# A change to a kernel

A Trainium2 kernel in raw Bass. Each change is traced through the code before it is run; then its result is given, and at the end why.

## The inputs

From the reference program:

~~~python
D_MODEL = 1024
BATCH = 1
SEQ = 512
DEPTH = 4
N_MIXERS = 3
EXPAND = 2
D_INNER = EXPAND * D_MODEL
CONF_KERNEL = 31
SHORT_KERNEL = 3
FOX_HEADS = 16
FOX_HEAD_DIM = D_INNER // FOX_HEADS
Q_BLOCK = 128
NORM_EPS = 1e-6
N_A = (DEPTH + 2) // 3
N_B = (DEPTH + 1) // 3
N_C = DEPTH // 3
DEPTH_2 = 1
HEAD_DIM = 64
N_HEADS_A = 8
N_IDX_HEADS = 8
IDX_DIM = 32
TOPK_TOKENS = 256
N_HEADS_B = 8
N_KV_GROUPS_B = 2
HEADS_PER_GROUP = N_HEADS_B // N_KV_GROUPS_B
CMP_BLOCK = 32
CMP_STRIDE = 16
CMP_HIDDEN = 128
SLC_BLOCK = 64
N_SLC_BLOCKS = 16
WINDOW = 512
FORCED_SCORE = 1.0e4
N_BUCKETS = 32
MAX_DISTANCE = 128
D_FF = 4 * D_MODEL
Q_BLOCK_A = 128
Q_BLOCK_B = 64
EPS = 1e-6
W_QA = N_HEADS_A * HEAD_DIM
W_KA = HEAD_DIM
W_VA = HEAD_DIM
W_QI = N_IDX_HEADS * IDX_DIM
W_KI = IDX_DIM
W_WI = N_IDX_HEADS
W_QB = N_HEADS_B * HEAD_DIM
W_KVB = 6 * N_KV_GROUPS_B * HEAD_DIM
W_GB = 3 * N_HEADS_B
W_GATE = 2 * D_MODEL
_drawn_inputs = setup_inputs
def setup_inputs(seed=0):
    out = dict(first_inputs(seed))
    for name, value in second_inputs(seed + 1).items():
        if name != "x":
            out[name + "_2"] = value
    return out
def setup_inputs(seed=0):
    import zlib
    import numpy as np
    out = dict(_drawn_inputs(seed))
    spreads = {}
    factors = {'a_conv_b': 3.935,
     'a_ln_b': 7.112,
     'b_q_norm': 3.692,
     'b_k_norm': 4.119,
     'norm_mix_2': 5.909,
     'cmp_pe_k_2': 8.0,
     'cmp_pe_v_2': 4.081,
     'norm_mlp_2': 3.504,
     'norm_final_2': 2.719}
    for name, (base, spread) in spreads.items():
        noise = np.random.default_rng([zlib.crc32(name.encode()), seed]).standard_normal(out[name].shape)
        drawn = base * np.exp(spread * noise) if base else spread * noise
        out[name] = __import__('jax').numpy.asarray(drawn.astype(out[name].dtype))
    for name, factor in factors.items():
        out[name] = (out[name] * factor).astype(out[name].dtype)
    return out
~~~

## The kernel

This version passes the check below. Parts that the changes do not touch are left out, as marked.

~~~python
from contextlib import ExitStack
import numpy as np
import concourse.bass as bass
from concourse import mybir
ALU = mybir.AluOpType
ACT = mybir.ActivationFunctionType
F32 = mybir.dt.float32
F32R = mybir.dt.float32r
P = 128
T = 512
NB = T // P
D = 1024
KD = D // P
E = 2048
KE = E // P
EPS = 1e-6
NEG = -1e30
TAPS = 31
PAD = TAPS - 1
UW = T + PAD
BUCKET_AT = list(range(17)) + [19, 21, 24, 27, 31, 35, 40, 46, 52, 59, 67, 77, 87, 99, 113]
NDIST = T + P
# ... lines 23 to 25 left out
        self.sem, self.n, self.at = sem, 0, {}
# ... lines 27 to 29 left out
    def then_inc(self, signal, *key, by=1):
        if self.ins is not None:
            self.ins.then_inc(signal.sem, by)
            return
        assert key not in signal.at, key
        signal.n += by
        signal.at[key] = signal.n
class Engine:
    def __init__(self, e):
        self.e, self.seen = e, {}
    def wait_ge(self, signal, *key):
        if self.e is not None and self.seen.get(signal, 0) < signal.at[key]:
            self.seen[signal] = signal.at[key]
            self.e.wait_ge(signal.sem, signal.at[key])
    def mm(self, o, l, r, first, last):
        return Op(None if self.e is None else self.e.matmul(o, l, r, start=first, stop=last, skip_group_check=True))
    def turn(self, o, i, identity):
        return Op(None if self.e is None else self.e.transpose(o, i, identity))
    def act(self, o, i, f, **kw):
        return Op(None if self.e is None else self.e.activation(o, i, f, **kw))
    def tt(self, o, a, b, op):
        return Op(None if self.e is None else self.e.tensor_tensor(o, a, b, op))
    def ts(self, o, a, s1, s2, op0, op1=None):
        if op1 is None:
            return Op(None if self.e is None else self.e.tensor_scalar(o, a, s1, None, op0))
        return Op(None if self.e is None else self.e.tensor_scalar(o, a, s1, s2, op0, op1))
    def stt(self, o, a, s, b, op0, op1):
        return Op(None if self.e is None else self.e.scalar_tensor_tensor(o, a, s, b, op0, op1))
    def copy(self, o, i):
        return Op(None if self.e is None else self.e.tensor_copy(o, i))
# ... lines 60 to 76 left out
    def ttr(self, o, a, b, scale, start, op0, op1, acc):
        return Op(None if self.e is None else self.e.tensor_tensor_reduce(o, a, b, scale, start, op0, op1, acc))
    def dma_add(self, o, i):
# ... lines 80 to 89 stand in the diff
            return ctx.enter_context(nc.sbuf_tensor(name, [P, cols], dt))
        signals = {}
        def sig(name):
            if name not in signals:
                signals[name] = Signal(ctx.enter_context(nc.semaphore(name)))
            return signals[name]
        X = sb("X", KD * T)
        WR = sb("WR", 2 * 2048)
# ... lines 98 to 101 left out
        identr = sb("identr", P, F32R)
        caus = sb("caus", P, F32R)
        MR = sb("MR", 1280, F32R)
        ident = sb("ident", P)
# ... lines 106 to 115 stand in the diff
        DG = sb("DG", 2 * T)
        AR = sb("AR", 21600)
        banks = [ctx.enter_context(nc.psum_tensor(f"ps{i}", [P, T], F32)) for i in range(8)]
        def t3(ap, a):
            return ap.rearrange("p (a b) -> p a b", a=a)
        def xs(k):
            return X[:, k * T:(k + 1) * T]
        def ar(o, n=T):
            return AR[:, o:o + n]
# ... lines 125 to 131 left out
        def small(n, *key):
            if key not in small_of:
                if small_at[0] + n > 512:
                    small_at[0] = 0
# ... lines 136 to 156 stand in the diff
            specs.append(("in", w, runs, used))
        def pairs(w, p, nk):
            for k in range(0, nk, 2):
                specs.append(("out", w, k, (p_mm, p, k + 1) if k < nk - 2 else (p_out, p, 7)))
        def wide(w, c0, used):
            specs.append(("wide", w, c0, used))
        def deep(w, k0, *c0, used):
# ... lines 164 to 220 left out
        def chunk_width(i):
            kind, _, what, _ = specs[i]
# ... lines 223 to 227 left out
        def raw_slot(i):
            return WR[:, slot_of(i) * 2048:(slot_of(i) + 1) * 2048]
        def two_runs(i):
            return specs[i][0] == "in" and [n for _, n in specs[i][2]] == [P, P]
        def halves(tile, i):
            kind, width = specs[i][0], chunk_width(i)
            t = tile[:, (i % 2) * 2048:(i % 2 + 1) * 2048] if tile is not WR else raw_slot(i)
            if kind == "deep":
                t = t.rearrange("p (k c) -> p k c", k=4)
                return [t[:, 0:2, 0:width], t[:, 2:4, 0:width]]
            if two_runs(i):
                return [t[:, n * 1024:(n + 1) * 1024].rearrange("p (k c) -> p k c", k=8) for n in range(2)]
            if kind == "in":
                t = t.rearrange("p (k c) -> p k c", k=8)
                return [t[:, :, 0:width]] if width <= 128 else [t[:, :, 0:128], t[:, :, 128:width]]
            t = t.rearrange("p (k c) -> p k c", k=2 if kind == "out" else 4)
            return [t[:, 0, :], t[:, 1, :]] if kind == "out" else [t[:, :, 0:256], t[:, :, 256:512]]
        w_landed = [sig("w_landed0"), sig("w_landed1")]
# ... lines 246 to 249 left out
        def wait_low(eng, i, n):
            if summed(i, n):
# ... lines 252 to 261 stand in the diff
                    wait_low(sp, before[-1], n)
# ... lines 263 to 285 stand in the diff
                    if n not in which:
                        continue
                    act.wait_ge(w_landed[i % 2], i, -1)
                    if i >= 2:
                        act.wait_ge(*(first_free[i - 2] if n == 0 and i - 2 in first_free and (two_runs(i) or specs[i][0] == "out") else specs[i - 2][3]))
                    act.act(h, r, ACT.Copy).then_inc(w_hi, i, n)
                    if summed(i, n):
                        act.act(halves(WL, i)[n], r, ACT.Copy, scale=-1.0).then_inc(w_hi, i, n, "low")
        def split_lo(pool, i, which=(0, 1)):
# ... lines 295 to 331 left out
        def gemm(pe, i, half, o, gen, last=None):
# ... lines 333 to 386 left out
        X_BANK = [7, 4, 5, 6, 3, 2, 1, 0]
        BY_SCALAR = 6
        def wait_x(eng, m, k):
            if m == 0:
                eng.wait_ge(*((sq_made, "x", k) if k < BY_SCALAR else (x0, k)))
            else:
                eng.wait_ge(x_new, (2, 5)[m - 1], k)
# ... lines 394 to 420 left out
        def mean_square_vector(dve, m):
            if m:
                dve.wait_ge(sq_summed, m)
            else:
                dve.wait_ge(x0, "sum", NB - 1)
            rsqrt_vector(dve, ("ms", m), banks[0 if m < 2 else 4][:, 0:NB] if m else small(NB, "x_sum"), NB, 1.0 / D)
            return small(NB, ("ms", m), 6)
        n_m = sig("n_m")
# ... lines 429 to 438 stand in the diff
            for k in range(0, KD, 2):
# ... lines 440 to 464 left out
        def scale_scalar(act, gen, g, squares, k):
            p = BEFORE[gen]
            nk = TILES[p]
            act.wait_ge(x_new, p, k)
            if k < 6:
                act.wait_ge(p_mm, p, nk - 8 + k)
            else:
                act.wait_ge(p_out, p, 7)
            act.act(hs(HH, k), xs(k), ACT.Copy, scale=g[:, k:k + 1]).then_inc(hh, gen, k)
            act.wait_ge(p_lop, p, nk - 2)
            act.wait_ge(p_lov, p, nk - 1)
            act.act(squares[k], xs(k), ACT.Square).then_inc(sq_row, gen, k)
# ... lines 477 to 555 left out
        def parts_scalar(act, p, first, src, wait_h_free, ready, done=0):
# ... lines 557 to 566 left out
        def parts_gpsimd(pool, p, first, src, ready, begin=(0, 2, 4)):
# ... lines 568 to 576 left out
        def part_low(eng, p, k, src):
            eng.wait_ge(p_hi, p, k)
            eng.tt(hs(HL, k % 8), src, hs(HH, k % 8), ALU.subtract).then_inc(low_part(p, k), p, k)
        def add_x(dve, p, n):
            dve.wait_ge(p_out, p, n)
            dve.tt(xs(n), xs(n), banks[n][:, :], ALU.add).then_inc(x_new, p, n)
        def scaled_vector(dve, p, gen, g):
            for n in range(8):
                add_x(dve, p, n)
                if 1 <= n < 6:
                    scale_vector(dve, gen, g, n - 1)
# ... lines 588 to 598 stand in the diff
        SM0 = HT[:, 0:P]
        scratch = nc.dram_tensor("bias_by_distance", (16, NDIST), F32).ap()
        x_landed = [x_in, sig("s_gin")]
        v_landed = sig("stored")
        def setup_sync(sp):
# ... lines 604 to 622 stand in the diff
        def setup_gpsimd(pool):
            pool.memset(ident[:, :], 0.0).then_inc(consts, "ident0")
# ... lines 625 to 627 left out
            pool.select(ident[:, :], ALU.not_equal, 1.0, [[-1, P]], 1).then_inc(consts, "ident")
            pool.select(SM0, ALU.is_ge, NEG, [[-1, P]], 1).then_inc(consts, "mask")
            pool.wait_ge(consts, "mask")
            pool.copy(identr[:, :], ident[:, :]).then_inc(consts, "identr")
            pool.copy(caus[:, :], SM0).then_inc(consts, "caus")
            split_lo(pool, 0, (0,))
        def setup_tensor(pe):
            pe.wait_ge(consts, "ident")
            for tb in range(NB):
                pe.wait_ge(x_landed[tb // 2], "x")
                for k in range(KD):
                    op = pe.turn(banks[X_BANK[k]][:, tb * P:(tb + 1) * P], XIN[:, tb * D + k * P:tb * D + (k + 1) * P],
# ... lines 640 to 661 stand in the diff
        def setup_vector(dve):
            dve.memset(TABLE[32:33, :], NEG).then_inc(tab_neg)
            dve.wait_ge(consts, "ident")
            sums = small(NB, "x_sum")
            for tb in range(NB):
                dve.wait_ge(x_landed[tb // 2], "x")
                row = XIN[:, tb * D:(tb + 1) * D]
                dve.ttr(SQUARED[tb], row, row, 1.0, 0.0, ALU.mult, ALU.add, sums[:, tb:tb + 1]).then_inc(x0, "sum", tb)
        def rest_of_x_vector(dve):
# ... lines 671 to 686 stand in the diff
        def setup_scalar(act):
            act.wait_ge(consts, "ones")
            act.act(small(1, "table"), ones[:, 0:1], ACT.Sqrt)
            rsqrt_scalar(act, ("ms", 0), NB)
            for k in range(BY_SCALAR):
                act.wait_ge(xt_made, k)
# ... lines 693 to 704 stand in the diff
        U = [ar(i * UW, UW) for i in range(KE)]
        AZ = [ar(KE * UW + i * T) for i in range(KE)]
        A0 = KE * (UW + T)
        SIG = [ar(A0 + i * T) for i in range(2)]
        ACC = [ar(A0 + (2 + i) * T) for i in range(2)]
        PROD = [ar(A0 + (4 + i) * T) for i in range(4)] + SQS + DGS[:1]
# ... lines 711 to 725 stand in the diff
                rest = slot == 2 * KE
                at = {"begin": [], "tap": [], "evac": [], "start": [], "add": [], "turn": []}
                lately = slot >= KE and plan[-1]["turn"]
# ... lines 729 to 738 left out
                def begin():
                    i = CHAIN[begun]
                    free = begun < 4 or emptied.get(CHAIN[begun - 4], slot) < slot
                    return i if free and i + (i >= 2) <= slot else None
                while begun < len(CHAIN) and begin() is not None:
# ... lines 744 to 750 stand in the diff
                        i = two[n % len(two)]
                        at["tap"].append((i, taps[i].pop(0)))
                        if not taps[i]:
                            ended[i] = slot
                for i in POOLED:
# ... lines 756 to 762 stand in the diff
                        i = two[n % len(two)]
                        at["add"].append((i, adds[i].pop(0)))
# ... lines 765 to 770 left out
        PLAN, LATE_EVAC, LATE_TURN = conv_plan()
# ... lines 772 to 774 left out
        TURN_BANK = {i: 3 for at in PLAN for i in at["turn"]}
        TURNS = [i for at in PLAN for i in at["turn"]] + LATE_TURN
        TURN_BANK.update(zip(TURNS[-2:], (2, 6)))
# ... lines 778 to 784 stand in the diff
            return ACC[POOLED.index(i) % 2]
        def wait_conv(eng, j, i):
            if i in POOL_TAPS:
                eng.wait_ge(a_add, j, i, ADDS[max(n for n, (m, k) in enumerate(ADDS) if m == i)][1])
            else:
                eng.wait_ge(a_ev, j, i)
        def wait_chain_bank(eng, j, i):
            n = CHAIN.index(i)
            if n >= 4:
                eng.wait_ge(a_ev, j, CHAIN[n - 4])
            elif j:
# ... lines 796 to 802 stand in the diff
            wait_conv(pe, j, i)
            n, b = TURNS.index(i), banks[TURN_BANK[i]]
# ... lines 805 to 838 left out
        def first_slot_tensor(pe, j):
# ... lines 840 to 860 left out
# ... lines 861 to 867 stand in the diff
                    op = add(1, wl, HH, k, True)
                op.then_inc(a_val, j, 0)
        def layer_a_tensor(pe, j):
# ... lines 871 to 874 left out
# ... lines 875 to 881 stand in the diff
                    if slot >= 2:
                        pe.wait_ge(a_u, j, slot - 2)
# ... lines 884 to 889 left out
                elif slot < 2 * KE - Z_LATE:
# ... lines 891 to 896 stand in the diff
                turn_u(pe, j, i)
            wait_chain_bank(pe, j, CHAIN[-1])
            for i in CHAIN[-4:]:
                pe.wait_ge(a_ev, j, i)
# ... lines 901 to 905 left out
        def layer_a_vector(dve, j):
            r = mean_square_vector(dve, j)
# ... lines 908 to 919 stand in the diff
                    dve.wait_ge(a_val, j, slot)
                    dve.tt(U[slot][:, PAD:], banks[(2 * slot + 1) % 3][:, :], SIG[slot % 2], ALU.mult).then_inc(
                        a_u, j, slot)
                some, turned = PLAN[slot]["tap"], PLAN[slot]["turn"] if slot < 2 * KE else []
                for n, (i, k) in enumerate(some):
# ... lines 925 to 927 left out
                    b = chain_bank(i)[:, :]
# ... lines 929 to 935 stand in the diff
                    for m in turned:
                        moments(dve, j, m)
            for i in PLAN[2 * KE]["turn"] + LATE_TURN:
# ... lines 939 to 958 left out
            for i in range(KE + 2):
# ... lines 960 to 965 left out
                if 1 <= i <= KE:
                    u = U[i - 1][:, PAD:]
                    dve.wait_ge(a_silu, j, i - 1)
                    dve.wait_ge(a_zs, j, i - 1)
                    dve.tt(u, u, AZ[i - 1], ALU.mult).then_inc(a_out, j, i - 1)
                if 1 <= i < KE:
# ... lines 972 to 989 stand in the diff
                act.wait_ge(consts, "a_pads", j)
                if POOLED.index(i) >= 2:
# ... lines 992 to 998 stand in the diff
            for i, k in some:
                if k < PAD:
# ... lines 1001 to 1007 left out
        def layer_a_scalar(act, j):
# ... lines 1009 to 1012 left out
            def silu_z(n):
# ... lines 1014 to 1016 left out
                act.act(AZ[n], banks[(2 + n) % 3][:, :], ACT.Silu).then_inc(a_zs, j, n)
            for slot in range(2 * KE + 1):
                n = PLAN[slot]["add"]
                if slot < KE:
                    split_hi(act, c0 + slot + 1, (0, 1) if slot == 0 else (1,))
                    starts_scalar(act, j, PLAN[slot])
                    products_scalar(act, j, n[:len(n) // 2])
                    act.wait_ge(a_gate, j, slot)
# ... lines 1025 to 1032 stand in the diff
                elif slot < 2 * KE - Z_LATE:
# ... lines 1034 to 1051 left out
            act.act(SIG[0], banks[4][:, :], ACT.Copy).then_inc(a_rb, j)
            act.wait_ge(dg_spread, ("lnm", j))
            act.act(SIG[1], banks[5][:, :], ACT.Copy).then_inc(a_mb, j)
# ... lines 1055 to 1061 stand in the diff
                part_scalar(act, p, i, u, lambda e, k: e.wait_ge(a_z, j, *(("last", k) if k < 7 else (KE - 1,))))
# ... lines 1063 to 1066 left out
                if i >= 5 and i % 2:
# ... lines 1068 to 1074 stand in the diff
                at_ = mine.index(k)
                if at_:
                    pool.wait_ge(a_add, j, i, mine[at_ - 1])
                else:
                    pool.wait_ge(a_prod, j, i, "start")
                acc, o = acc_of(i), U[i][:, PAD:] if k == mine[-1] else acc_of(i)
                if k < PAD:
                    pool.wait_ge(a_prod, j, i, k)
# ... lines 1083 to 1127 left out
        SQUARES = {1: [ar(16 * T + k * T) for k in range(KD)], 2: [ar((22 + k) * T) for k in range(KD)],
# ... lines 1129 to 1175 left out
        RAW, QN, KN, CB = ([ar(B1 + (2 * n + i) * T) for i in range(2)] for n in range(4))
# ... lines 1177 to 1335 left out
        def values_vector(dve, g):
            for tb in (1, 3):
# ... lines 1338 to 1340 left out
                dve.ts(BV[g % 2][:, tb * T:(tb + 1) * T], banks[tb][:, :], RT[:, tb:tb + 1], None, ALU.mult).then_inc(
                    b_vev_v, g, tb)
        def keep_vector(dve, h, half):
# ... lines 1344 to 1347 left out
                dve.wait_ge(b_cum)
# ... lines 1349 to 1355 stand in the diff
                    dve.wait_ge(b_s, h - 2, 3)
# ... lines 1357 to 1382 left out
        def layer_b_vector(dve):
# ... lines 1384 to 1428 left out
                            b_var, h, half)
# ... lines 1430 to 1436 stand in the diff
            for tb in (0, 2):
# ... lines 1438 to 1441 left out
                act.act(BV[g % 2][:, tb * T:(tb + 1) * T], banks[tb][:, :], ACT.Copy, scale=RT[:, tb:tb + 1]).then_inc(
# ... lines 1443 to 1449 left out
        def layer_b_scalar(act):
# ... lines 1451 to 1471 left out
            for h in range(18):
# ... lines 1473 to 1500 left out
                if h < 16:
# ... lines 1502 to 1508 left out
                    for half in range(2):
                        act.wait_ge(b_y, h, 0, half)
                        act.act(BY2[half], BY2[half], ACT.Exp, scale=-0.5).then_inc(b_y, h, 1, half)
# ... lines 1512 to 1518 stand in the diff
            pool.memset(TRI, 1.0).then_inc(consts, "tri0")
# ... lines 1520 to 1522 left out
            pool.copy(onesr, ones[:, :]).then_inc(consts, "onesr")
# ... lines 1524 to 1552 left out
        c_v, c_y, c_z = sig("c_v"), sig("c_y"), sig("c_z")
        CY = [ar(i * T) for i in range(KE)]
        CS = [ar((16 + i) * T) for i in range(2)]
        CZ = [ar((18 + i) * T) for i in range(2)]
        CU = [ar(20 * T + i * (T + 2), T + 2) for i in range(2)]
        def layer_c_tensor(pe):
# ... lines 1559 to 1578 left out
                    spread(pe, ("rms", 2), 1, banks[6][:, :])
# ... lines 1580 to 1586 stand in the diff
                dve.wait_ge(c_g, i, 0)
# ... lines 1588 to 1592 left out
                if i >= 2:
                    dve.wait_ge(c_y, i - 2)
# ... lines 1595 to 1619 left out
        def layer_c_scalar(act):
            for i in range(KE):
# ... lines 1622 to 1628 left out
                if i == KE - 1:
                    for k in range(6):
# ... lines 1631 to 1637 stand in the diff
                         lambda e, k: e.wait_ge(c_v, k, 7), 6)
            for k in range(KD):
                square(act, 1, k)
        def layer_c_gpsimd(pool):
            pool.wait_ge(p_out, 1, 7)
            for s in range(2):
                pool.memset(CU[s][:, 0:2], 0.0).then_inc(consts, "c_pads", s)
# ... lines 1645 to 1664 left out
        BIAS = take(8 * T)
# ... lines 1666 to 1769 left out
        BEST = best_steps(1, 2) + best_steps(3)
        def best_vector(dve, at, count, end):
            while count and at[0] < end:
                what, i, turn = BEST[at[0]]
# ... lines 1774 to 1850 left out
        def compressed_vector(dve, *blocks):
# ... lines 1852 to 1855 left out
            for i in blocks:
                c0 = 128 * i + 96
                bias = t3(BIAS, 8)[:, :, c0 - 16 * (ncmp[i] - 1):c0 + 1:16][:, :, ::-1]
# ... lines 1859 to 1927 left out
        def pair_scores_vector(dve, u, i, e):
# ... lines 1929 to 1938 left out
            bias = u.bias[e][:, 0:n][:, ::-1]
            if u.n >= 8 and i:
                dve.wait_ge(u_shp, "fill", u.n, i, e)
                bias = u.p[e][i]
# ... lines 1943 to 2184 left out
        def second_vector(dve):
# ... lines 2186 to 2276 left out
                            part_low(dve, 4, k, MIX[k])
# ... lines 2278 to 2284 stand in the diff
            split_hi(act, CS0 + 2)
# ... lines 2286 to 2346 left out
                    split_hi(act, FIRST_F - 3)
# ... lines 2348 to 2354 stand in the diff
                sp.dma(gate_rows[n], STAGE).then_inc(s_gout, n, by=16)
                if n in (9, 11, 12):
                    gates_back_sync(sp, (9, 11, 12).index(n))
            if m == 7:
                gates_back_sync(sp, 3)
        def gates_back_sync(sp, m):
            if m < 3:
                sp.wait_ge(u_w, 7, 1)
# ... lines 2363 to 2368 left out
        def table_gpsimd(pool, n, h0, first, count):
            src = bass.AP(scratch.tensor, (h0 + first) * NDIST, [[1, P], [NDIST, count], [1, T]])
# ... lines 2371 to 2454 left out
        def feed_forward_vector(dve):
# ... lines 2456 to 2466 left out
                part_low(dve, 5, k, FH[k])
# ... lines 2468 to 2474 stand in the diff
                if n % 2 == 0:
# ... lines 2476 to 2500 left out
        e_xg, e_t, e_v, e_a, stored = sig("e_xg"), sig("e_t"), sig("e_v"), sig("e_a"), sig("stored")
        XG = [ar(k * T) for k in range(KD)]
# ... lines 2503 to 2533 left out
        def sync_program(e):
            sp = Engine(e)
# ... lines 2536 to 2540 left out
            for n, (tb, q) in enumerate(DONE):
                sp.wait_ge(e_a if n % 2 else e_v, tb, q)
                sp.dma(out[0, tb * P:(tb + 1) * P, q * T:(q + 1) * T], YOUT[tb][:, q * T:(q + 1) * T]).then_inc(
                    stored, tb, q, by=16)
# ... lines 2545 to 2591 left out
        def _(eng):
            sync_program(eng)
        @block.tensor
        def _(eng):
            tensor_program(eng)
        @block.vector
        def _(eng):
            vector_program(eng)
        @block.scalar
        def _(eng):
            scalar_program(eng)
# ... lines 2603 to 2629 stand in the diff
~~~

## The check

Each version is built for the chip and then run in the instruction-level simulator with its race detector on. The run must end, and the outputs must be finite and agree with the reference within bounds. A version can fail by a data race, a semaphore race, a deadlock, NaN or inf, wrong values, a read of memory that it has not written, or a refusal by the build. The simulator fills memory that was never written with NaN and refuses most reads of bytes that still belong to an earlier tile.

## Change 1, to the kernel above

~~~diff
--- before.py
+++ after.py
@@ -80,10 +80,29 @@
         return Op(None if self.e is None else self.e.dma_start(o, i, accum_op=ALU.add))
     def dma(self, o, i):
         return Op(None if self.e is None else self.e.dma_start(o, i))
-def build_program(nc, x, a_norm, a_w_in, a_conv_w, a_conv_b, a_ln_g, a_ln_b, a_w_out, b_norm,
-                  b_w_in, b_f_bias, b_q_norm, b_k_norm, b_w_out, c_norm, c_w_in, c_conv_w, c_w_out,
-                  norm_mix, w_in, pe_k, w1_k, w2_k, pe_v, w1_v, w2_v, rel_bias, w_branch_a,
-                  w_branch_b, w_out, norm_mlp, w_mlp_in, w_mlp_out, norm_final, onehot, out):
+VECTORS = (("a_norm", 16), ("b_norm", 8), ("c_norm", 8), ("norm_mix_2", 8), ("norm_mlp_2", 8), ("norm_final_2", 8),
+           ("c_conv_w", 48), ("b_q_norm", 1), ("b_k_norm", 1), ("a_conv_b", 32), ("a_ln_g", 32), ("a_ln_b", 32),
+           ("a_conv_w", 992))
+N_EARLY = sum(n for _, n in VECTORS[:-1])
+def lay_out_vectors(inputs):
+    return np.concatenate([np.asarray(inputs[name]).reshape(n, P).T for name, n in VECTORS], axis=1)
+def lay_out_chunk(kind, w, what):
+    rows = w.reshape(-1, P, w.shape[-1]).transpose(1, 0, 2)
+    if kind == "out":
+        return rows[:, what:what + 2, :].reshape(P, 2048)
+    if kind == "wide":
+        return rows[:, :, what:what + 512].reshape(P, 2048)
+    if kind == "in" and [n for _, n in what] == [P, P]:
+        return np.concatenate([rows[:, :, c:c + P].reshape(P, 1024) for c, _ in what], axis=1)
+    runs, rows = (what, rows) if kind == "in" else (what[0], rows[:, what[1]:what[1] + 4, :])
+    chunk, o = np.zeros((P, rows.shape[1], 2048 // rows.shape[1]), np.float32), 0
+    for c, n in runs:
+        chunk[:, :, o:o + n] = rows[:, :, c:c + n]
+        o += n
+    return chunk.reshape(P, 2048)
+def build_program(nc, x, vectors, b_f_bias, pe_k, w1_k, w2_k, pe_v, w1_v, w2_v, rel_bias, onehot, out,
+                  a_w_in, a_w_out, b_w_in, b_w_out, c_w_in, c_w_out, w_in, w_branch_a, w_branch_b, w_out,
+                  w_mlp_in, w_mlp_out):
     ctx = ExitStack()
     with ctx:
         def sb(name, cols, dt=F32):
@@ -106,10 +125,9 @@
         ones = sb("ones", P)
         ST = sb("ST", 400)
         RT = sb("RT", 32)
-        VA = sb("VA", 112)
-        VB = sb("VB", 96)
+        VEC = sb("VEC", N_EARLY + 992)
         VQ = sb("VQ", 1)
-        CW = sb("CW", 2 * 496)
+        CW = VEC[:, N_EARLY:N_EARLY + 992]
         SM = sb("SM", 512)
         HT = sb("HT", 2 * T)
         SQ = sb("SQ", 2 * T)
@@ -136,21 +154,10 @@
                 small_of[key] = SM[:, small_at[0]:small_at[0] + n]
                 small_at[0] += n
             return small_of[key]
-        VA_ROWS = (("a_norm", a_norm.rearrange("a (k p) -> (a k) p", p=P), 16),
-                   ("b_norm", b_norm.rearrange("a (k p) -> (a k) p", p=P), 8),
-                   ("c_norm", c_norm.rearrange("a (k p) -> (a k) p", p=P), 8),
-                   ("norm_mix", norm_mix.rearrange("a (k p) -> (a k) p", p=P), 8),
-                   ("norm_mlp", norm_mlp.rearrange("a (k p) -> (a k) p", p=P), 8),
-                   ("norm_final", norm_final.rearrange("(k p) -> k p", p=P), 8),
-                   ("c_conv", c_conv_w.rearrange("a k (t p) -> (a k t) p", p=P), 48),
-                   ("q_norm", b_q_norm, 1), ("k_norm", b_k_norm, 1))
-        VB_ROWS = (("conv_b", a_conv_b), ("ln_g", a_ln_g), ("ln_b", a_ln_b))
-        va, vb, NVA = {}, {}, 0
-        for name, _, n in VA_ROWS:
-            va[name] = VA[:, NVA:NVA + n]
-            NVA += n
-        for n, (name, _) in enumerate(VB_ROWS):
-            vb[name] = VB[:, 32 * n:32 * n + 32]
+        vec, at = {}, 0
+        for name, n in VECTORS:
+            vec[name] = VEC[:, at:at + n]
+            at += n
         specs = []
         first_free = {}
         def cols(w, *runs, used):
@@ -252,10 +259,8 @@
                 eng.wait_ge(w_sum[i % 2][n], i)
             else:
                 eng.wait_ge(w_lo, i, n)
+        weights = nc.dram_tensor("in_weights", (len(specs), P, 2048), F32, kind="ExternalInput").ap()
         def load_chunk(sp, i):
-            kind, w, what, _ = specs[i]
-            slot = raw_slot(i)
-            src = w.rearrange("(k p) n -> p k n", p=P)
             before = [m for m in range(max(0, i - 9), i) if slot_of(m) == slot_of(i)]
             if before:
                 for n in range(len(halves(WR, before[-1]))):
@@ -263,23 +268,10 @@
             if i == C_BR + 1:
                 sp.wait_ge(u_t, 11, 0, 1)
                 sp.wait_ge(s_gout, 13)
-            if kind in ("in", "deep"):
-                dst = slot.rearrange("p (k c) -> p k c", k=8 if kind == "in" else 4)
-                runs = what if kind == "in" else what[0]
-                if kind == "deep":
-                    src = src[:, what[1]:what[1] + 4, :]
-                o = 0
-                for n, (c0, width) in enumerate(runs):
-                    to = halves(WR, i)[n] if two_runs(i) else dst[:, :, o:o + width]
-                    sp.dma(to, src[:, :, c0:c0 + width]).then_inc(
-                        w_landed[i % 2], i, n - len(runs), by=16)
-                    o += width
-            elif kind == "out":
-                sp.dma(slot.rearrange("p (k c) -> p k c", k=2), src[:, what:what + 2, :]).then_inc(
-                    w_landed[i % 2], i, -1, by=16)
-            else:
-                sp.dma(slot.rearrange("p (k c) -> p k c", k=4), src[:, :, what:what + 512]).then_inc(
-                    w_landed[i % 2], i, -1, by=16)
+            parts = 2 if two_runs(i) else 1
+            for n in range(parts):
+                cut = slice(2048 * n // parts, 2048 * (n + 1) // parts)
+                sp.dma(raw_slot(i)[:, cut], weights[i][:, cut]).then_inc(w_landed[i % 2], i, n - parts, by=16)
         def split_hi(act, i, which=(0, 1)):
             if i < len(specs):
                 for n, (r, h) in enumerate(zip(halves(WR, i), halves(WH, i))):
@@ -429,10 +421,10 @@
         def normalise_tensor(pe, j):
             spread(pe, ("norm", j), 0, banks[7][:, :])
         def normalise_vector(dve, j):
-            gen, g, bc = 3 * j, va["a_norm"][:, 8 * j:8 * j + 8], banks[7]
+            gen, g, bc = 3 * j, vec["a_norm"][:, 8 * j:8 * j + 8], banks[7]
             for k in range(KD):
                 dve.wait_ge(dg_spread, ("norm", j))
-                dve.wait_ge(vec_v, "va")
+                dve.wait_ge(v_landed, "early")
                 dve.wait_ge(consts, "caus")
                 wait_x(dve, j, k)
                 dve.stt(N_TILES[k], xs(k), g[:, k:k + 1], bc[:, :], ALU.mult, ALU.mult).then_inc(n_m, j, k)
@@ -588,11 +580,9 @@
             for k in (5, 6, 7):
                 scale_vector(dve, gen, g, k)
         x_in, small_in, consts = sig("x_in"), sig("small_in"), sig("consts")
-        xt_made, vec_turned = sig("xt_made"), sig("vec_turned")
-        vec_v, vec_a = sig("vec_v"), sig("vec_a")
+        xt_made, q_scaled = sig("xt_made"), sig("q_scaled")
         bias_mm, bias_sb, bias_out, tab_neg = sig("bias_mm"), sig("bias_sb"), sig("bias_out"), sig("tab_neg")
         XIN = ar(0, NB * D)
-        S_A, S_B, S_C = ar(4096, P), ar(4224, P), ar(4352, 8 * P)
         TABLE, ONEH = ar(5400, 16), ar(5416, NDIST)
         GD = ar(10000, NDIST)
         SQUARED = [ar(12000 + tb * D, D) for tb in range(NB)]
@@ -604,19 +594,9 @@
             for n in range(2):
                 sp.dma(t3(XIN, NB)[:, 2 * n:2 * n + 2, :],
                        x[0, 2 * n * P:2 * (n + 1) * P, :].rearrange("(b p) d -> p b d", p=P)).then_inc(x_landed[n], "x", by=16)
-            o = 0
-            for name, ap, n in VA_ROWS:
-                sp.dma(S_A[o:o + n, :], ap).then_inc(v_landed, name, by=16)
-                o += n
-            for n, (name, ap) in enumerate(VB_ROWS):
-                sp.dma(S_B[32 * n:32 * n + 32, :], ap.rearrange("a (k p) -> (a k) p", p=P)).then_inc(
-                    v_landed, name, by=16)
+            sp.dma(VEC[:, 0:N_EARLY], vectors[:, 0:N_EARLY]).then_inc(v_landed, "early", by=16)
             load_chunk(sp, 0)
-            for j in range(2):
-                rows = a_conv_w[j].rearrange("k (t p) -> (k t) p", p=P)
-                for q in range(4):
-                    sp.dma(S_C[0:124, (4 * j + q) * P:(4 * j + q + 1) * P], rows[124 * q:124 * q + 124, :]).then_inc(
-                        small_in, "conv_w", j, q, by=16)
+            sp.dma(CW, vectors[:, N_EARLY:N_EARLY + 992]).then_inc(v_landed, "taps", by=16)
             sp.dma(TABLE[0:32, :], rel_bias).then_inc(small_in, "rel_bias", by=16)
             sp.dma(ONEH[0:33, :], onehot).then_inc(small_in, "all", by=16)
             load_chunk(sp, 1)
@@ -640,22 +620,10 @@
                                  ident[:, :])
                     if tb == NB - 1:
                         op.then_inc(xt_made, k)
-            pe.wait_ge(v_landed, VB_ROWS[-1][0])
-            wait_x(pe, 0, X_BANK.index(4))
-            pe.turn(banks[4][:, 0:NVA], S_A[0:NVA, :], ident[0:NVA, 0:NVA])
-            pe.turn(banks[4][:, 128:224], S_B[0:96, :], ident[0:96, 0:96]).then_inc(vec_turned, "v")
             wait_x(pe, 0, X_BANK.index(7))
-        def vectors_tensor(pe):
-            pe.wait_ge(small_in, "all")
-            wait_x(pe, 0, X_BANK.index(6))
-            for j in range(2):
-                for q in range(4):
-                    op = pe.turn(banks[5 + j][:, q * 124:(q + 1) * 124], S_C[0:124, (4 * j + q) * P:(4 * j + q + 1) * P],
-                                 ident[0:124, 0:124])
-                op.then_inc(vec_turned, "c", j)
         def biases_tensor(pe):
             pe.wait_ge(tab_neg)
-            pe.wait_ge(vec_v, "vb")
+            pe.wait_ge(small_in, "all")
             wait_x(pe, 0, X_BANK.index(3))
             pe.mm(banks[4][0:16, :], TABLE[0:33, :], ONEH[0:33, 0:T], True, True)
             pe.mm(banks[3][0:16, 0:P], TABLE[0:33, :], ONEH[0:33, T:NDIST], True, True).then_inc(bias_mm)
@@ -671,16 +639,11 @@
             for k in range(BY_SCALAR, KD):
                 dve.wait_ge(xt_made, k)
                 dve.copy(xs(k), banks[X_BANK[k]][:, :]).then_inc(x0, k)
-        def vectors_vector(dve):
-            dve.wait_ge(vec_turned, "v")
-            dve.copy(VA[:, 0:NVA], banks[4][:, 0:NVA]).then_inc(vec_v, "va")
-            dve.copy(VB[:, 0:96], banks[4][:, 128:224]).then_inc(vec_v, "vb")
         def biases_vector(dve):
             dve.wait_ge(bias_mm)
             dve.copy(GD[0:16, 0:T], banks[4][0:16, :]).then_inc(bias_sb, 0)
             dve.copy(GD[0:16, T:NDIST], banks[3][0:16, 0:P]).then_inc(bias_sb, 1)
-            dve.wait_ge(vec_v, "va")
-            dve.ts(VQ[:, :], va["q_norm"], P ** -0.5, None, ALU.mult).then_inc(vec_v, "vq")
+            dve.ts(VQ[:, :], vec["b_q_norm"], P ** -0.5, None, ALU.mult).then_inc(q_scaled)
         def biases_gpsimd(pool):
             pool.wait_ge(bias_sb, 1)
             pool.dma(scratch, GD[0:16, :]).then_inc(bias_out, by=16)
@@ -693,12 +656,8 @@
                 act.act(xs(k), banks[X_BANK[k]][:, :], ACT.Copy).then_inc(sq_made, "x", k)
                 if k == 2:
                     split_hi(act, 0, (0,))
-        def vectors_scalar(act):
-            for j in range(2):
-                act.wait_ge(vec_turned, "c", j)
-                act.act(CW[:, j * 496:(j + 1) * 496], banks[5 + j][:, 0:496], ACT.Copy).then_inc(vec_a, j)
         a_sig, a_u, a_zs = sig("a_sig"), sig("a_u"), sig("a_zs")
-        a_init, a_tap, a_ev = (sig(n) for n in ("a_init", "a_tap", "a_ev"))
+        a_diag, a_init_p, a_init_a, a_tap, a_ev = (sig(n) for n in ("a_diag", "a_init_p", "a_init_a", "a_tap", "a_ev"))
         a_prod, a_add, a_turn, a_mom = sig("a_prod"), sig("a_add"), sig("a_turn"), sig("a_mom")
         a_agg, a_mr, a_rb, a_mb = sig("a_agg"), sig("a_mr"), sig("a_rb"), sig("a_mb")
         a_ln, a_silu, a_out = sig("a_ln"), sig("a_silu"), sig("a_out")
@@ -711,15 +670,18 @@
         RING = len(PROD)
         N_TILES = halfs(HT) + SQS + [DGS[1], PROD[2], PROD[3], DGS[0]]
         REST = DGS[1]
+        DIAG = [ar(A0 + 8 * T + i * P, P) for i in range(5)]
         MV, MRS = ST[:, 384:392], ST[:, 392:396]
         BY = MV.rearrange("p (b s) -> p s b", s=2)
-        POOL_TAPS = {0: 12, 1: 6, 3: PAD, 5: PAD, 8: PAD, 11: 14, 12: PAD}
+        POOL_TAPS = {2: PAD, 4: PAD, 7: PAD, 10: PAD, 12: 24}
         CHAIN = [i for i in range(KE) if POOL_TAPS.get(i, 0) < PAD]
+        PE_BEGINS = CHAIN[3:]
+        LAST_TAP = {i: PAD - 2 if i in PE_BEGINS else PAD - 1 for i in CHAIN}
+        BY_PE = [(i, k) for i in PE_BEGINS for k in (PAD, PAD - 1)]
         POOLED = sorted(POOL_TAPS)
-        SHARED = [i for i in POOLED if POOL_TAPS[i] < PAD]
         Z_LATE = 3
         def conv_plan():
-            taps = {i: list(range(POOL_TAPS.get(i, 0), PAD)) for i in CHAIN}
+            taps = {i: list(range(POOL_TAPS.get(i, 0), LAST_TAP[i] + 1)) for i in CHAIN}
             adds = {i: list(range(PAD)) if POOL_TAPS[i] == PAD else list(range(1, POOL_TAPS[i])) + [PAD] for i in POOLED}
             plan, begun, open_, ended, emptied, done, turned, pooled = [], 0, [], {}, {}, {}, [], []
             for slot in range(2 * KE + 1):
@@ -744,7 +706,7 @@
                     at["begin"].append(CHAIN[begun])
                     open_.append(CHAIN[begun])
                     begun += 1
-                room = PAD * KE if rest else 14 if slot < 6 else 15 - (slot % 4 == 3) if slot < KE else 7 + slot % 2
+                room = PAD * KE if rest else (15) if slot < KE else (7)
                 for n in range(room):
                     two = [i for i in open_ if taps[i]][:2]
                     if two:
@@ -756,7 +718,7 @@
                     if i < slot and i not in pooled and len([m for m in pooled if adds[m]]) < 2:
                         pooled.append(i)
                         at["start"].append(i)
-                room = PAD * KE if rest else 8 - (slot % 4 == 3) if slot < KE else 3 + (slot % 3 == 0)
+                room = PAD * KE if rest else (8) if slot < KE else (3 + slot % 2)
                 for n in range(room):
                     two = [i for i in pooled if adds[i] and (adds[i][0] < PAD or emptied.get(i, slot) < slot)]
                     if two:
@@ -778,7 +740,7 @@
         def conv_w(j, k, i):
             return CW[:, j * 496 + k * 16 + i:j * 496 + k * 16 + i + 1]
         def a_vec(name, j, i):
-            return vb[name][:, 16 * j + i:16 * j + i + 1]
+            return vec[name][:, 16 * j + i:16 * j + i + 1]
         def chain_bank(i):
             return banks[4 + CHAIN.index(i) % 4]
         def acc_of(i):
@@ -796,7 +758,6 @@
                 eng.wait_ge(x_new, 2, 4 + n)
             elif n < 3:
                 eng.wait_ge(bias_sb, 1)
-                eng.wait_ge(vec_a, 1)
             else:
                 eng.wait_ge(n_m, j, KD - 1)
         def turn_u(pe, j, i):
@@ -861,7 +822,6 @@
             if j:
                 op.then_inc(a_val, j, 0)
             else:
-                vectors_tensor(pe)
                 biases_tensor(pe)
                 wait_low(pe, c0, 1)
                 for k in range(8):
@@ -875,7 +835,6 @@
             normalise_tensor(pe, j)
             if j == 0:
                 wait_x(pe, 0, X_BANK.index(4))
-                pe.wait_ge(vec_v, "vb")
             keep_clock(pe, j, banks[1 if j else 4], 6 if j else 8)
             for slot in range(2 * KE + 1):
                 if slot < KE:
@@ -891,6 +850,14 @@
                     z_tensor(pe, j, slot - KE)
                 elif slot == 2 * KE - Z_LATE:
                     z_tensor(pe, j, KE - 3)
+                for i in PLAN[slot]["begin"]:
+                    if i in PE_BEGINS:
+                        pe.wait_ge(a_u, j, i)
+                        wait_chain_bank(pe, j, i)
+                        for k in (PAD, PAD - 1):
+                            pe.wait_ge(a_diag, j, i, k)
+                            pe.mm(chain_bank(i)[:, :], DIAG[BY_PE.index((i, k)) % 5], U[i][:, k:k + T], k == PAD,
+                                  k < PAD).then_inc(a_init_p, j, i, k)
                 for i in PLAN[slot]["turn"]:
                     turn_u(pe, j, i)
             for i in LATE_TURN:
@@ -908,12 +875,12 @@
             dve.wait_ge(rs_dve, ("ms", j), "r")
             diagonal(dve, ("norm", j), 0, r)
             if j == 0:
-                vectors_vector(dve)
                 rest_of_x_vector(dve)
             normalise_vector(dve, j)
             if j == 0:
                 biases_vector(dve)
             dve.wait_ge(consts, "a_pads", j)
+            dve.wait_ge(v_landed, "taps")
             for slot in range(2 * KE + 1):
                 if slot < KE:
                     dve.wait_ge(a_sig, j, slot)
@@ -929,7 +896,10 @@
                     if k > POOL_TAPS.get(i, 0):
                         dve.wait_ge(a_tap, j, i, k - 1)
                     else:
-                        dve.wait_ge(a_init, j, i)
+                        if i in PE_BEGINS:
+                            dve.wait_ge(a_init_p, j, i, PAD - 1)
+                        else:
+                            dve.wait_ge(a_init_a, j, i)
                         dve.wait_ge(a_u, j, i)
                     dve.stt(b, U[i][:, k:k + T], conv_w(j, k, i), b, ALU.mult, ALU.add).then_inc(a_tap, j, i, k)
                 if len(some) <= 5:
@@ -972,18 +942,26 @@
                     centre(i)
                 if i % 2 and i >= 3:
                     part_low(dve, 3 * j, i - 2, U[i - 2][:, PAD:])
-            scaled_vector(dve, 3 * j, 3 * j + 1, va["norm_mix" if j else "b_norm"])
+            scaled_vector(dve, 3 * j, 3 * j + 1, vec["norm_mix_2" if j else "b_norm"])
+        def diagonals_scalar(act, j, i):
+            for k in (PAD, PAD - 1):
+                n = BY_PE.index((i, k))
+                if n >= 5:
+                    act.wait_ge(a_init_p, j, *BY_PE[n - 5])
+                act.act(DIAG[n % 5], ident[:, :], ACT.Copy, scale=conv_w(j, k, i)).then_inc(a_diag, j, i, k)
         def evacuate_scalar(act, j, i):
-            act.wait_ge(a_tap, j, i, PAD - 1)
-            if i in SHARED and i != SHARED[0]:
-                wait_conv(act, j, SHARED[SHARED.index(i) - 1])
-            o = REST if i in SHARED else U[i][:, PAD:]
-            act.act(o, chain_bank(i)[:, :], ACT.Identity, bias=a_vec("conv_b", j, i)).then_inc(a_ev, j, i)
+            act.wait_ge(a_tap, j, i, LAST_TAP[i])
+            o = REST if i in POOL_TAPS else U[i][:, PAD:]
+            act.act(o, chain_bank(i)[:, :], ACT.Identity, bias=a_vec("a_conv_b", j, i)).then_inc(a_ev, j, i)
         def begins_scalar(act, j, at):
             for i in at["begin"]:
-                act.wait_ge(a_u, j, i)
-                wait_chain_bank(act, j, i)
-                act.act(chain_bank(i)[:, :], U[i][:, PAD:], ACT.Copy, scale=conv_w(j, PAD, i)).then_inc(a_init, j, i)
+                n = CHAIN.index(i)
+                if i not in PE_BEGINS:
+                    act.wait_ge(a_u, j, i)
+                    wait_chain_bank(act, j, i)
+                    act.act(chain_bank(i)[:, :], U[i][:, PAD:], ACT.Copy, scale=conv_w(j, PAD, i)).then_inc(a_init_a, j, i)
+                if n + 1 < len(CHAIN) and CHAIN[n + 1] in PE_BEGINS:
+                    diagonals_scalar(act, j, CHAIN[n + 1])
         def starts_scalar(act, j, at):
             for i in at["start"]:
                 act.wait_ge(a_u, j, i)
@@ -992,7 +970,7 @@
                     wait_conv(act, j, POOLED[POOLED.index(i) - 2])
                 if POOL_TAPS[i] == PAD:
                     act.act(acc_of(i), U[i][:, PAD:], ACT.Identity, scale=conv_w(j, PAD, i),
-                            bias=a_vec("conv_b", j, i)).then_inc(a_prod, j, i, "start")
+                            bias=a_vec("a_conv_b", j, i)).then_inc(a_prod, j, i, "start")
                 else:
                     act.act(acc_of(i), U[i][:, 0:T], ACT.Copy, scale=conv_w(j, 0, i)).then_inc(a_prod, j, i, "start")
         def products_scalar(act, j, some):
@@ -1025,8 +1003,7 @@
                     if slot >= 2:
                         act.wait_ge(a_u, j, slot - 2)
                     act.act(SIG[slot % 2], banks[2 * slot % 3][:, :], ACT.Sigmoid).then_inc(a_sig, j, slot)
-                    if j == 0 and slot == 0:
-                        vectors_scalar(act)
+                    act.wait_ge(v_landed, "taps")
                     split_hi(act, c0 + slot + 2, (0,))
                     begins_scalar(act, j, PLAN[slot])
                     products_scalar(act, j, n[len(n) // 2:])
@@ -1055,7 +1032,7 @@
             for i in range(KE):
                 u = U[i][:, PAD:]
                 act.wait_ge(a_ln, j, i, 1)
-                act.act(u, u, ACT.Silu, scale=a_vec("ln_g", j, i), bias=a_vec("ln_b", j, i)).then_inc(a_silu, j, i)
+                act.act(u, u, ACT.Silu, scale=a_vec("a_ln_g", j, i), bias=a_vec("a_ln_b", j, i)).then_inc(a_silu, j, i)
                 if i == 0:
                     silu_z(KE - 3)
                 act.wait_ge(a_out, j, i)
@@ -1068,7 +1045,7 @@
                     split_hi(act, c0 + KE + KE // 2 + i // 2)
             split_hi(act, c0 + KE + KE)
             for k in range(KD):
-                scale_scalar(act, 3 * j + 1, va["norm_mix" if j else "b_norm"], SQUARES[3 * j + 1], k)
+                scale_scalar(act, 3 * j + 1, vec["norm_mix_2" if j else "b_norm"], SQUARES[3 * j + 1], k)
         def conv_gpsimd(pool, j, some):
             for i, k in some:
                 mine = [m for n, m in ADDS if n == i]
@@ -1349,7 +1326,7 @@
             dve.copy(RAW[half], banks[half][:, :]).then_inc(b_raw, h, half)
         def normal_vector(dve, h):
             s = h % 2
-            for half, (o, g) in enumerate(((QN[s], VQ[:, 0:1]), (KN[s], va["k_norm"]))):
+            for half, (o, g) in enumerate(((QN[s], VQ[:, 0:1]), (KN[s], vec["b_k_norm"]))):
                 y, raw = BY2[half], RAW[half]
                 dve.wait_ge(b_y, h, 1, half)
                 if h >= 2:
@@ -1430,7 +1407,7 @@
             for k in range(3, KE, 2):
                 dve.wait_ge(b_o, k)
                 part_low(dve, 1, k, BZ[k])
-            scaled_vector(dve, 1, 2, va["c_norm"])
+            scaled_vector(dve, 1, 2, vec["c_norm"])
         def values_scalar(act, g):
             split_hi(act, V_CHUNK[g] + 1)
             split_hi(act, V_CHUNK[g] + 2)
@@ -1512,7 +1489,7 @@
             parts_scalar(act, 1, FIRST_C - 8, BZ, lambda e, k: e.wait_ge(b_p, 15, 1), lambda e, k: e.wait_ge(b_o, k),
                          2)
             for k in range(KD):
-                scale_scalar(act, 2, va["c_norm"], SQUARES[2], k)
+                scale_scalar(act, 2, vec["c_norm"], SQUARES[2], k)
         def layer_b_gpsimd(pool):
             pool.wait_ge(p_out, 0, 7)
             pool.dma(FB, bass.AP(b_f_bias.tensor, 0, [[0, P], [1, 16]])).then_inc(b_fb, by=16)
@@ -1580,7 +1557,7 @@
             project_tensor(pe, 2, FIRST_A[1] - 8)
         def layer_c_vector(dve):
             def w(k, i):
-                return va["c_conv"][:, k * 16 + i:k * 16 + i + 1]
+                return vec["c_conv_w"][:, k * 16 + i:k * 16 + i + 1]
             rms_vector(dve, 2, banks[7], 1)
             for i in range(KE):
                 s, b, y = i % 2, banks[4 * (i % 2):4 * (i % 2) + 4], CY[i]
@@ -1631,7 +1608,7 @@
                         act.wait_ge(c_v, k, 7)
                         part_scalar(act, 2, k, CY[k], lambda e, k: e.wait_ge(c_g, "last", k))
                 act.wait_ge(c_v, i, 1)
-                act.act(CY[i], CU[i % 2][:, 2:], ACT.Copy, scale=va["c_conv"][:, 32 + i:33 + i]).then_inc(c_y, i)
+                act.act(CY[i], CU[i % 2][:, 2:], ACT.Copy, scale=vec["c_conv_w"][:, 32 + i:33 + i]).then_inc(c_y, i)
                 act.wait_ge(c_v, i, 2)
                 act.act(CZ[i % 2], CZ[i % 2], ACT.Silu).then_inc(c_z, i)
             parts_scalar(act, 2, FIRST_A[1] - 8, CY, lambda e, k: e.wait_ge(c_g, *(("last", k) if k < 7 else (KE - 1, 3))),
@@ -2278,7 +2255,7 @@
             for k in (5, 7):
                 dve.wait_ge(s_mix, k)
                 part_low(dve, 4, k, MIX[k])
-            scaled_vector(dve, 4, 5, va["norm_mlp"])
+            scaled_vector(dve, 4, 5, vec["norm_mlp_2"])
         def second_scalar(act):
             split_hi(act, CS0 + 1)
             rms_scalar(act, 4)
@@ -2348,7 +2325,7 @@
             for c in range(2, KD // 2 + 1):
                 split_hi(act, FIRST_F - 4 + c)
             for k in range(KD):
-                scale_scalar(act, 5, va["norm_mlp"], SQUARES[5], k)
+                scale_scalar(act, 5, vec["norm_mlp_2"], SQUARES[5], k)
         def gates_sync(sp, m):
             for n in (2 * m, 2 * m + 1) if m < 5 else (10, 11) if m == 5 else (12, 13) if m == 6 else ():
                 sp.wait_ge(s_gq, n)
@@ -2468,7 +2445,7 @@
             for n in range(KD):
                 add_x(dve, 5, n)
                 dve.wait_ge(x_new, 5, n)
-                dve.ts(XG[n], xs(n), va["norm_final"][:, n:n + 1], None, ALU.mult).then_inc(e_xg, n)
+                dve.ts(XG[n], xs(n), vec["norm_final_2"][:, n:n + 1], None, ALU.mult).then_inc(e_xg, n)
             add_last_squares(dve, 2)
         def feed_forward_scalar(act):
             for n in range(32):
@@ -2603,27 +2580,28 @@
         @block.gpsimd
         def _(eng):
             gpsimd_program(eng)
-_INS = ["x", "a_norm", "a_w_in", "a_conv_w", "a_conv_b", "a_ln_g", "a_ln_b", "a_w_out", "b_norm", "b_w_in", "b_f_bias",
-        "b_q_norm", "b_k_norm", "b_w_out", "c_norm", "c_w_in", "c_conv_w", "c_w_out", "norm_mix_2", "w_in_2",
-        "cmp_pe_k_2", "cmp_w1_k_2", "cmp_w2_k_2", "cmp_pe_v_2", "cmp_w1_v_2", "cmp_w2_v_2", "rel_bias_2",
-        "w_branch_a_2", "w_branch_b_2", "w_out_2", "norm_mlp_2", "w_mlp_in_2", "w_mlp_out_2", "norm_final_2"]
+    return [chunk[0:3] for chunk in specs]
+_INS = ["x", "b_f_bias", "cmp_pe_k_2", "cmp_w1_k_2", "cmp_w2_k_2", "cmp_pe_v_2", "cmp_w1_v_2", "cmp_w2_v_2", "rel_bias_2"]
+_WEIGHTS = ["a_w_in", "a_w_out", "b_w_in", "b_w_out", "c_w_in", "c_w_out", "w_in_2", "w_branch_a_2", "w_branch_b_2",
+            "w_out_2", "w_mlp_in_2", "w_mlp_out_2"]
 def kernel(**inputs):
     import concourse.bacc as _bacc
     from concourse.bass_utils import run_bass_kernel_spmd as _run
     nc = _bacc.Bacc("TRN2", target_bir_lowering=False, num_devices=1)
-    arrays, args = {}, []
-    for name in _INS:
-        a = np.ascontiguousarray(inputs[name])
-        arrays[f"in_{name}"] = a
-        args.append(nc.dram_tensor(f"in_{name}", a.shape, mybir.dt.from_np(a.dtype), kind="ExternalInput").ap())
     onehot = np.zeros((33, NDIST), np.float32)
     ends = BUCKET_AT[1:] + [NDIST]
     for n, (first, end) in enumerate(zip(BUCKET_AT, ends)):
         onehot[n, first + 127:end + 127] = 1.0
     onehot[32, 0:127] = 1.0
-    arrays["in_onehot"] = onehot
-    args.append(nc.dram_tensor("in_onehot", onehot.shape, mybir.dt.float32, kind="ExternalInput").ap())
+    small = {name: np.asarray(inputs[name]) for name in _INS} | {"onehot": onehot}
+    small = {"x": small.pop("x"), "vectors": lay_out_vectors(inputs)} | small
+    arrays, args = {}, []
+    for name, a in small.items():
+        a = np.ascontiguousarray(a)
+        arrays[f"in_{name}"] = a
+        args.append(nc.dram_tensor(f"in_{name}", a.shape, mybir.dt.from_np(a.dtype), kind="ExternalInput").ap())
     args.append(nc.dram_tensor("out_y", (1, T, D), mybir.dt.float32, kind="ExternalOutput").ap())
-    build_program(nc, *args)
+    chunks = build_program(nc, *args, *(np.asarray(inputs[name]) for name in _WEIGHTS))
+    arrays["in_weights"] = np.stack([lay_out_chunk(*chunk) for chunk in chunks])
     r = _run(nc, [arrays], core_ids=[0])
     return r.results[0]["out_y"]
~~~

### Trace

1. Hunks in diff order.
- `VECTORS`, `N_EARLY`, `lay_out_vectors`, `lay_out_chunk`: host layout; `build_program` gets a new signature.
- `VEC` replaces `VA` and `VB`; `CW` becomes a slice of it. `vec` replaces `va`/`vb`.
- `weights` DRAM tensor; `load_chunk` copies contiguous halves or a whole chunk.
- `setup_sync`: two DMAs on `v_landed`, keys "early" and "taps". The staging areas, PE turns, `vec_turned`, `vec_v`, `vec_a` are gone; `q_scaled` is new.
- `DIAG` tiles; new `POOL_TAPS`, `PE_BEGINS`, `LAST_TAP`, `BY_PE`; new plan rooms.
- `a_init` splits into `a_init_p` (PE) and `a_init_a` (scalar); `a_diag` is new.
- Waits `vec_a`, `vec_v` are dropped; renamed vector reads; `kernel` builds the arrays.

2. Host layout. `N_EARLY` = 16+5·8+48+1+1+3·32 = 202, so `VEC` has 1194 columns against 112+96+992 = 1200 before. `reshape(n, P).T` of `a_conv_w` puts tap k, tile i, layer j at column j·496+k·16+i, which is what `conv_w` reads. `c_conv_w` gives k·16+i likewise. The arguments go x, vectors, `_INS[1:]`, onehot, out, then weights, matching the signature. Closed.

3. Chunks. "out": two rows of 1024; "wide": four of 512; "in": eight of 256, or two 1024-column blocks when both runs are 128; "deep": four of 512. `halves` views the slot identically. Two-run chunks increment with keys -2 and -1, and `split_hi` waits for `(i, -1)`, the total. Closed.

4. DIAG space. A0 = 16·(542+512) = 16864; `A0 + 8 * T` = 20960, and five tiles of 128 end at 21600, the width of `AR`. `PROD` in AR ends at 20960, so nothing of the printed layer A tiles overlaps.

5. Chain. Full pooled tiles are 2, 4, 7, 10, so `CHAIN` = 0,1,3,5,6,8,9,11,12,13,14,15 and `PE_BEGINS` = 5,6,8,9,11,12,13,14,15; `BY_PE` has 18 entries. First trip: i=5 is at chain index 3, bank 7; k=30 starts and k=29 accumulates, and DVE then does taps 0..28. Middle: i=12 does taps 24..28, with 0..23 pooled and the chain's part added through `REST`. Last: i=15, entries 16 and 17. Every tap appears once.

6. Does PE read the pad column 29 before its memset? It waits `a_u, j, i`; DVE incremented that after `dve.wait_ge(consts, "a_pads", j)`. The order carries over. Tile operands are fp32 SBUF, output a 512-column fp32 bank: legal.

7. Can the DIAG ring lock up? For PE member q the scalar engine waits on entries 2q-5 and 2q-4, that is members q-3 and q-2, while it begins member q-1. Member q-2's diagonals were issued when member q-3 began (or CHAIN[2] for q=2 and below), so PE can pass. For n >= 4 its bank wait needs `a_ev` of `CHAIN[n-4]`, emptied in an earlier slot by the plan's `emptied < slot`. Its `a_u` belongs to a tile with i+1 ≤ slot. No cycle is visible; part of the scheduler is left out.

8. Banks. Removing `vectors_tensor` removes its turns into banks 5 and 6, so `vec_a` protected nothing else there. `wait_chain_bank` keeps `bias_sb, 1` for n<3. X tiles 1 to 3 in banks 4 to 6 are copied out by the scalar engine, and `bias_sb, 1` follows those copies through PE's `wait_x` and `bias_mm`. Closed.

9. Now the vector DMAs, the replacement for the removed waits. On the sync queue:
`sp.dma(VEC[:, 0:N_EARLY], ...).then_inc(v_landed, "early", by=16)`
`load_chunk(sp, 0)`
`sp.dma(CW, ...).then_inc(v_landed, "taps", by=16)`.
Values: "early" = 16, "taps" = 32. Does the sync engine wait between them? `load_chunk` with i=0 has an empty `before`, and i is not `C_BR + 1`; it only issues DMA. No wait stands between them, so both DMAs are in flight on one semaphore.

10. Who waits at 16? `normalise_vector` does `dve.wait_ge(v_landed, "early")` and then reads `g[:, k:k + 1]` from `VEC[:, 0:16]`. Can 16 be reached without the early DMA landing? The Trainium skill's DMA page states that a DMA's engines finish independently, each adding +1, that two DMAs in flight sharing one semaphore can meet a wait for the first through the second's increments, and that completion is not FIFO per issuing engine. So yes: a mix of early and taps increments satisfies 16.

11. Does another wait before that read force the order? DVE waits on `dg_spread`, `consts` "caus" and x signals. None that DVE passes before the wait for 16 or before its first such read (k = 0) derives from the early DMA; the only other `v_landed` waiters printed are `dve.wait_ge(v_landed, "taps")`, later, and the scalar's "taps" after its first sigmoid. Chunk 0 landing has its own semaphore, which DVE does not wait for before the wait for 16.

12. Was the same shape present before? Previously twelve DMAs shared `v_landed`, but the one printed wait was for `VB_ROWS[-1][0]`, the total issued then. `small_in` is likewise waited at "all". The two halves of x, waited separately, have two semaphores (`x_landed = [x_in, sig("s_gin")]`). The intermediate wait on `v_landed` is thus new.

13. Scalar's own reads. `begins_scalar` in slot 0 follows the "taps" wait at 32, the full count of both DMAs, so `conv_w` and `a_conv_b` are safe. `starts_scalar` precedes that wait, but starts need i < slot, so slot 0 has none. `VQ` is read in layer B; `q_scaled` is incremented by DVE, and `normal_vector` runs there after DVE's waits on its own later `a_tap` increments, which cover the write of `VQ`. Closed.

14. Weighing. Layout, space, bank reuse and the DIAG ring close. What remains is the wait for 16 on `v_landed`, which increments of two unordered DMAs can meet. The program structure shows it on every schedule, so the race detector is expected to report it as a semaphore race, ahead of any wrong value; in practice the early DMA would probably land in time and the numbers come out right. The forecast is a semaphore race on `v_landed`.

Verdict before the run: it fails with a semaphore race (chance of passing: 14 in 100).

### Result

The version failed with a semaphore race.

~~~text
SemaphoreRace: DVE (I-13853) waits for semaphore $155 stored >= 16, which can be met by SP (I-54) (incremented it to 16) and also by SP (I-57) (incremented it to 32): on hardware the wait may pass after either.
~~~

## Trying a fix

Steps 9 and 10 found it: `SP (I-54)` is likely the "early" DMA (16), `SP (I-57)` the "taps" DMA (32), on `$155 stored`. The taps need another count, waited for in full; `small_in`, already waited for at "all", spares a new semaphore and keeps the early wait early.

~~~diff
--- before.py
+++ after.py
@@ -597,5 +597,5 @@
             sp.dma(VEC[:, 0:N_EARLY], vectors[:, 0:N_EARLY]).then_inc(v_landed, "early", by=16)
             load_chunk(sp, 0)
-            sp.dma(CW, vectors[:, N_EARLY:N_EARLY + 992]).then_inc(v_landed, "taps", by=16)
+            sp.dma(CW, vectors[:, N_EARLY:N_EARLY + 992]).then_inc(small_in, "taps", by=16)
             sp.dma(TABLE[0:32, :], rel_bias).then_inc(small_in, "rel_bias", by=16)
             sp.dma(ONEH[0:33, :], onehot).then_inc(small_in, "all", by=16)
@@ -881,5 +881,5 @@
                 biases_vector(dve)
             dve.wait_ge(consts, "a_pads", j)
-            dve.wait_ge(v_landed, "taps")
+            dve.wait_ge(small_in, "all")
             for slot in range(2 * KE + 1):
                 if slot < KE:
@@ -1004,5 +1004,5 @@
                         act.wait_ge(a_u, j, slot - 2)
                     act.act(SIG[slot % 2], banks[2 * slot % 3][:, :], ACT.Sigmoid).then_inc(a_sig, j, slot)
-                    act.wait_ge(v_landed, "taps")
+                    act.wait_ge(small_in, "all")
                     split_hi(act, c0 + slot + 2, (0,))
                     begins_scalar(act, j, PLAN[slot])
~~~

`v_landed` reaches 16 by the early DMA alone; the output DMAs that share it come after all the compute. `small_in` reaches 48 at "all", which counts taps, `rel_bias` and `onehot`. The scalar engine no longer waits for the early DMA itself, but its reads of `a_conv_b` follow `a_u` or `a_tap`, which follow DVE's wait. Left-out users of `small_in`, or a race behind the new PE starts that the first message hid, remain possible; a pass is likelier. Chance of passing: 77 in 100.

The patched version passed the check.

The run confirms that no count is ambiguous now in the simulator; the patched version was not run on a chip. The patch cures the fault. DVE's wait adds no order, since `bias_mm` already follows `small_in` at "all"; the scalar engine may hold one `split_hi` for two small loads. "after all the compute" is false: each output DMA follows `e_a` or `e_v` for its own part. What the wait for 16 needs is only that they are ordered after it or after the early load; the lines that signal `e_a` and `e_v` are left out, and the passing run reports no such race. No other place needs mending.

## Why change 1 failed

A smaller count on a semaphore that two loads in flight share does not show which load has landed; the rule comes from the DMA skill page (one semaphore per in-flight load). Before the change, the printed wait was for the full total of the twelve vector loads, 192, which no mix could meet early. On a chip the read could return stale values: the same page reports stale partitions seen on trn2 from this sharing.

The trace in hindsight. The forecast was right. Steps 9 and 10 decided it, and they hold. Step 7 rests partly on left-out scheduler lines, as it says; step 11 also leans on left-out `spread` lines for `dg_spread`. Step 14's "would probably land in time" is a guess that no run shows. The pass of the patched version supports the closures of the ring, space and layout in the simulator, since it changes only the semaphore that the taps load counts on and the two waits for it. The trace named no second fault, and none showed.

To carry over. When a wait counts only the earlier of several DMAs on one semaphore, check that each later one is ordered after that wait or after the completion of the DMAs that it counts; if one is ordered after neither, the smaller count does not prove that the first load has landed.
